# A change to a kernel

A Trainium2 kernel in raw Bass. Each change is traced through the code before it is run; then its result is given, and at the end why.

## The inputs

From the reference program:

~~~python
D_MODEL = 1024
BATCH = 1
SEQ = 512
DEPTH = 2
GRID_W = 64
CTX_LEN = 256
HEAD_DIM = 64
N_HEADS_TOTAL = D_MODEL // HEAD_DIM
A_HEADS = N_HEADS_TOTAL // 2
A_KV_HEADS = A_HEADS // 4
A_REP = A_HEADS // A_KV_HEADS
B_HEADS = N_HEADS_TOTAL // 4
C_HEADS = N_HEADS_TOTAL // 4
DIFF_DIM = HEAD_DIM // 2
WIN_H_MAX = 8
WIN_W = 16
Q_BLOCK = 128
FFN_DIM = ((8 * D_MODEL // 3 + 127) // 128) * 128
ROPE_THETA = 10000.0
EPS = 1e-6
IN_SIZES = (A_HEADS * HEAD_DIM, A_KV_HEADS * HEAD_DIM, A_KV_HEADS * HEAD_DIM,
            B_HEADS * HEAD_DIM, B_HEADS * HEAD_DIM, B_HEADS * HEAD_DIM,
            C_HEADS * HEAD_DIM, C_HEADS * HEAD_DIM, C_HEADS * HEAD_DIM)
IN_COLS = A_HEADS * HEAD_DIM + 2 * A_KV_HEADS * HEAD_DIM + 3 * B_HEADS * HEAD_DIM + 3 * C_HEADS * HEAD_DIM
CHUNK = 64
QBLOCK = 128
MIX_WIDTH = D_MODEL
CONV_WIDTH = MIX_WIDTH // 4
CONV_K = 3
ATT_WIDTH = (MIX_WIDTH - CONV_WIDTH) // 2
DSA_HEADS = ATT_WIDTH // HEAD_DIM
ROPE_DIM = HEAD_DIM // 4
def setup_inputs(seed=0):
    out = dict(first_inputs(seed))
    for name, value in second_inputs(seed + 1).items():
        if name != "x":
            out[name + "_2"] = value
    return out
def setup_inputs(seed=0):
    import zlib
    import numpy as np
    out = dict(_drawn_inputs(seed))
    spreads = {}
    factors = {'b_ada': 3.048,
     'g_norm1': 8.0,
     'gq_a': 8.0,
     'gk_a': 8.0,
     'gq_b': 8.0,
     'gk_b': 8.0,
     'rpb_b': 8.0,
     'gq_c': 8.0,
     'gk_c': 8.0,
     'lambda_q1': 8.0,
     'lambda_k1': 8.0,
     'lambda_q2': 8.0,
     'lambda_k2': 6.825,
     'g_subln': 21.672,
     'g_norm2': 8.0,
     'conv_b': 8.0,
     'rel_bias_2': 3.241}
    for name, (base, spread) in spreads.items():
        noise = np.random.default_rng([zlib.crc32(name.encode()), seed]).standard_normal(out[name].shape)
        drawn = base * np.exp(spread * noise) if base else spread * noise
        out[name] = __import__('jax').numpy.asarray(drawn.astype(out[name].dtype))
    for name, factor in factors.items():
        out[name] = (out[name] * factor).astype(out[name].dtype)
    return out
~~~

## The kernel

This version passes the check below. Parts that the changes do not touch are left out, as marked.

~~~python
import math
from contextlib import ExitStack
import numpy as np
import concourse.bass as bass
from concourse import mybir
F32 = mybir.dt.float32
F32R = mybir.dt.float32r
I32 = mybir.dt.int32
ALU = mybir.AluOpType
ACT = mybir.ActivationFunctionType
AX = mybir.AxisListType
P = 128
D = 1024
KT = D // P
SEQ = 512
CTX = 256
MEM = 256
DEPTH = 2
# ... lines 19 to 23 left out
FT = FFN // P
# ... lines 25 to 35 left out
AHEAD = 2
# ... lines 37 to 45 left out
def constant_arrays():
# ... lines 47 to 51 left out
    pair = np.zeros((P, P), np.float32)
# ... lines 53 to 87 left out
def weight_chunks():
    chunks, ids = [], {}
    def add(key, name, layer, k0, nk, pieces):
        ids.setdefault(key, []).append(len(chunks))
        chunks.append((name, layer, k0, nk, pieces))
# ... lines 93 to 100 left out
                add(("qkv", s, l), "w_in", l, 0, KT, tile["pieces"])
# ... lines 102 to 114 left out
    for l in range(DEPTH):
        for tile in mixer_tiles():
            add(("mix_in", l), "w_in_2", l, 0, KT, tile["pieces"])
# ... lines 118 to 125 left out
        for step in ffn_steps(GROUPS_2, 1):
            if step[0] == "up":
                _, g, j, _ = step
                add(("ff", l), "w_ff1_2", l, 0, KT, cols((GROUPS_2[g][0] + j) * P))
            else:
                _, g, n = step
# ... lines 132 to 137 stand in the diff
    l = key[2]
# ... lines 139 to 148 stand in the diff
GROUPS_1 = [(0, 8), (8, 8), (16, 6)]
GROUPS_2 = [(0, 8), (8, 8), (16, 8), (24, 8)]
def ffn_steps(groups, parts):
    steps = []
    for g in range(len(groups) + 1):
        if g < len(groups):
            steps += [("up", g, j, part) for j in range(groups[g][1]) for part in range(parts)]
# ... lines 156 to 174 left out
        tiles.append(dict(kind="v", col=n * P, pieces=[(0, P, c)]))
# ... lines 176 to 182 left out
    before = [m for m in range(j) if m % 2 == j % 2 and ("blk" in tiles[m] or is_value(tiles[m]))]
# ... lines 184 to 186 left out
    t.append(dict(kind="qk", slot=6, rope=2, scale=1.0, pieces=[(32 * j, 32, 1536) for j in range(4)]))
    t.append(dict(kind="dv", pieces=[(0, 64, 1216), (64, 64, 1568)]))
    t += [dict(kind="qk", slot=m, rope=0, scale=0.125, pieces=[(0, P, 768 + P * m)]) for m in range(3)]
    t.append(dict(kind="qk", slot=3, rope=0, scale=1.0, pieces=[(0, 64, 1152), (64, 64, 1152)]))
# ... lines 191 to 195 left out
CHUNKS, IDS = weight_chunks()
INDEX_STEPS = [(t, h) for t in (3, 2, 1) for h in range(8)]
INDEX_FIRST = 4
ROUNDS = {3: (1, 1, 1, 3, 3, 3, 4), 2: (4, 4, 4, 4), 1: (4, 4, 4, 4)}
ROUND_STEPS = [(t, sum(ROUNDS[t][:i]), n) for t in (3, 2, 1) for i, n in enumerate(ROUNDS[t])]
def index_logits(step, half):
    pair = 2 * (step - INDEX_FIRST) + half - 1 if step < INDEX_FIRST + 3 else step - INDEX_FIRST + 2 if half == 0 else -1
# ... lines 203 to 209 left out
def build(nc, A, out, counts):
# ... lines 211 to 216 left out
    def mark(name, key, by=1):
        totals[name] = totals.get(name, 0) + by
        assert (name, key) not in marked, (name, key)
        marked.add((name, key))
        counts[name, key] = totals[name]
        return sems[name], by
    def at(name, key):
        if strict:
            return sems[name], counts[name, key]
        return sems[name], counts.get((name, key), 1)
    marked = set()
    strict = bool(counts)
    with ctx:
        def sb(name, shape, dt=F32, where=ctx):
            return where.enter_context(nc.sbuf_tensor(name, shape, dt))
        XT = sb("x_t", [P, KT, SEQ])
        CT = sb("ctx_t", [P, KT, CTX])
        HH = sb("h_hi", [P, KT, SEQ], F32R)
        HL = sb("h_lo", [P, KT, SEQ], F32R)
# ... lines 236 to 240 left out
        WORK = sb("work", [P, 4 * 768])
        PACK = sb("const_sb", [P, 8 * P + 64 + 2 + 6 + 1])
        PRM = sb("params", [P, NGRP, P])
        MOD = sb("mod", [P, DEPTH, 48, 2])
# ... lines 245 to 250 left out
        EPSC = sb("eps_cols", [P, 4])
# ... lines 252 to 259 left out
        TOK = sb("tok_stats", [P, 11, 4])
        WARM = sb("table_warm", [P, 16])
        PS = ctx.enter_context(nc.psum_tensor("psum", [P, 8, 512], F32))
# ... lines 263 to 293 left out
        PT = sb("probs_t", [P, 2, 12 * P], where=ph)
# ... lines 295 to 350 left out
        def row_pieces(name):
            c0, n = PCOL[name]
            view = ROW_VIEWS[name] if name in ROW_VIEWS else A[name].rearrange("l (r p) -> (l r) p", p=P)
            a = c0
            while a < c0 + n:
# ... lines 356 to 362 stand in the diff
        def _(sp):
            def rest_of_rows():
# ... lines 365 to 368 left out
                for i, name in enumerate(("lambda_q1", "lambda_k1", "lambda_q2", "lambda_k2")):
                    for l in range(DEPTH):
                        sp.dma_start(LAMV[:, l, i, :], A[name][l:l + 1, :].broadcast_to([P, 32])).then_inc(
                            *mark("lam_in", "last" if (i, l) == (3, DEPTH - 1) else (name, l), 16))
                sp.dma_start(RELC[:, :], bass.AP(A["rel_reversed"].tensor, 0, [[0, P], [REL_SIZE, 12]]),
                             allow_slow_non_contiguous=True).then_inc(*mark("rows_in", "rel_const", 16))
            for i in range(4):
# ... lines 376 to 379 left out
                sp.dma_start(WA[:, i, :, :], w).then_inc(*mark(f"ada_in{i}", "first", 16))
            def table(l, n):
                if n == 0:
                    if l == 0:
                        sp.wait_ge(*at("first_used", ADA_FIRST - 1))
                    else:
                        sp.wait_ge(*at("h_hi", (("n1", "c", l), 0)))
# ... lines 387 to 399 left out
            for c, (name, layer, k0, nk, pieces) in enumerate(CHUNKS):
# ... lines 401 to 409 left out
                if c >= NRAW:
                    sp.wait_ge(*at("w_used" if CHUNKS[c - NRAW][0] == "w_ada" else "w_lo", c - NRAW))
# ... lines 412 to 436 left out
        def lin_bank(i):
            return i % 4
        RMS = [(kind, s, l) for l in range(DEPTH) for kind in ("n1", "n2") for s in streams(l if kind == "n2" else 0)]
        def tok(S):
            return TOK[:, RMS.index(S), 0:TOKENS[S[1]] // P]
        LN_MEAN, LN_VAR, LN_STD, LN_SHIFT = (TOK[:, len(RMS) + i, :] for i in range(4))
# ... lines 443 to 450 left out
        def lo_on_pool(S, k):
            return S[0] in ("ln2", "ln3") and k % 4 != 3
        def ada_last(S, i):
            return [(l, b) for l, b, j in ada_beside(S, i) if j == 3] if i >= 0 else []
        def attention_plan_1(stream, layer):
            nt = TOKENS[stream] // P
# ... lines 457 to 459 left out
            steps, turns, groups = [], [], []
# ... lines 461 to 491 left out
        def attention_plan_2(layer):
            steps, turns, groups = [], [], []
# ... lines 494 to 515 left out
        def attention_plan_3(layer):
            steps, turns, groups = [], [], []
            for t in range(4):
                qc = slice(t * P, (t + 1) * P)
                for pair in range(2):
                    lanes = [[(MQ[:, 4 * pair + 2 * lane + i, qc], MK[:, 4 * pair + 2 * lane + i, :]) for i in range(2)]
                             for lane in range(2)]
                    steps.append(dict(lanes=lanes, nk=MEM, adds=[[], []], mix=None))
                    v = [[MV[:, i, 512 * pair + P * e:512 * pair + P * e + P] for i in range(2)] for e in range(4)]
                    turns.append(dict(parts=[(len(steps) - 1, 0), (len(steps) - 1, 1)], v=v, t=t, group=len(groups)))
# ... lines 526 to 532 stand in the diff
                u["after"] = u["parts"][-1][0]
                u["nk"] = steps[u["after"]]["nk"]
                u["last"] = q == len(turns) - 1 or turns[q + 1]["group"] != u["group"]
                u["first"] = q == 0 or turns[q - 1]["group"] != u["group"]
                for i, lane in u["parts"]:
                    steps[i]["turn"] = q
            att["after"] = {u["after"]: q for q, u in enumerate(turns)}
            att["ends"] = {u["after"]: u["group"] for u in turns if u["last"]}
            for q, u in enumerate(turns):
# ... lines 542 to 607 left out
            k = att["groups"][o]["tile"]
# ... lines 609 to 612 left out
        def diff_out(att, o):
            k0 = 0 if att["S"][1] == "x" else SEQ
            return QK[:, 3 + att["groups"][o]["tile"], k0:k0 + att["nt"] * P]
        def att_scaled(att):
            if att["S"][0] == "att3":
                return ACC[:, :].rearrange("p (k c) -> p k c", c=P)
            return ACC[:, 0:att["nt"] * P]
        def out_bank(att, o):
            return 6 if att["one_out"] else 6 + o % 2
        @block.gpsimd
# ... lines 623 to 631 stand in the diff
            def short_conv(l):
                for m in range(2):
                    cb, cc, ch = (QK2[:, 13 + 2 * i + m, :] for i in range(3))
                    tap_of = QK2[:, 4, :]
                    for i in range(3):
                        pool.wait_ge(*at("raw_copied", (("mix_in", l), 8 + 2 * i + m)))
# ... lines 638 to 646 left out
            for c, (name, _, _, nk, _) in enumerate(CHUNKS):
                if c in norms:
                    S = norms[c]
                    for k in range(KT):
                        if lo_on_pool(S, k):
                            pool.wait_ge(*at("h_hi", (S, k)))
                            nc.gpsimd.tensor_tensor(HL[:, k, :], XT[:, k, :], HH[:, k, :].bitcast(F32),
                                                    ALU.subtract).then_inc(*mark("h_lo_pool", (S, k)))
# ... lines 655 to 666 left out
        def _(pe):
            def product(out_ap, lhs, rhs, nk, normed=None, amid=None, ready=None):
                for k in range(nk):
                    if k == 4 and amid is not None:
                        amid()
                    if ready is not None:
                        pe.wait_ge(*ready(k))
                    if normed is not None:
                        pe.wait_ge(*at("h_lo_pool" if lo_on_pool(normed, k) else "h_lo", (normed, k)))
# ... lines 676 to 679 left out
            def weights(c):
                w = (WH[:, c % NSPLIT], WL[:, c % NSPLIT])
                pe.wait_ge(*at("w_lo", c))
                return w
            def tile_t(c, out_ap, acts, T, nk=KT, normed=None, amid=None, ready=None):
                w = weights(c)
# ... lines 686 to 691 stand in the diff
                        b = (2 * i + half) % 4
                        if 2 * i + half >= 4:
# ... lines 694 to 704 left out
            def tok_rows(bank, column):
                for t in range(column.shape[1]):
                    m = pe.matmul(PS[:, bank, t * P:(t + 1) * P], column[:, t:t + 1].broadcast_to([P, P]), IDENT, start=True,
                                  stop=True)
                return m
            def rms_stat(S):
# ... lines 711 to 715 left out
                tok_sum(ACC, TOKENS[S[1]] // P, bank, 0).then_inc(*mark("stat_done", S))
            def spread(S):
                pe.wait_ge(*at("tok_rstd", S))
                tok_rows(7, tok(S)).then_inc(*mark("rstd_spread", S))
            def ln_shift(ln, S):
                pe.wait_ge(*at("resid", (S, 0 if ln[0] != "ln3" else KT * (len(GROUPS_2) - 1))))
                pe.matmul(PS[:, ln_bank(ln) + 2, :], MEAN.broadcast_to([P, P]), XT[:, 0, :], start=True, stop=True).then_inc(*mark("shift_done", ln))
# ... lines 723 to 735 left out
            def ada(S, i, before):
                for l, b, j in ada_beside(S, i):
# ... lines 738 to 742 left out
                    ada_product(7, lambda k: w[:, k, :], 2, 2 * j, 2 * j, KT).then_inc(*mark("w_used", c))
# ... lines 744 to 748 left out
                return m
            def project(S, tiles, cs, T, rots, normed, beside=lambda i, half: None, ready=None):
# ... lines 751 to 761 stand in the diff
                        aux_bank_free(S, tiles, j)
                        pe.matmul(PS[:, 4 + j % 2, 0:T], BLK[tiles[j]["blk"]], SQ[j % 2][:, 0:T], start=True,
                                  stop=True).then_inc(*mark("blk_done", (S, j)))
                    if 0 <= j < n and is_value(tiles[j]):
                        pe.wait_ge(*at("raw_copied", (S, j)))
                        aux_bank_free(S, tiles, j)
                        if S[0] == "mix_in" and j > INDEX_FIRST:
                            pe.wait_ge(*at("idx_relu", (S[1], len(INDEX_STEPS) - 1)))
                        elif S[0] == "mix_in":
# ... lines 771 to 773 left out
                    if 0 <= j < n and tiles[j]["kind"] == "qk" and tiles[j]["rope"] is not None:
                        if "blk" in tiles[j]:
                            pe.wait_ge(*at("qk_step", (S, j, "norm")))
# ... lines 777 to 785 left out
            def out_ready(att):
                S, groups = att["S"], att["groups"]
                def ready(k):
# ... lines 789 to 801 left out
            def attend(att, before=(), before_turn=(), before_value=(), beside=None):
                S, steps, turns, groups, PTt = att["S"], att["steps"], att["turns"], att["groups"], att["PT"]
# ... lines 804 to 916 left out
            def ffn(S, cs, T, groups, parts, normed, ln=None, before_last=None):
                up = 0
                down = 0
                for n, step in enumerate(ffn_steps(groups, parts)):
                    if step[0] == "up":
                        if up >= 4:
                            if parts == 2:
# ... lines 924 to 930 stand in the diff
                        if down >= 4:
                            pe.wait_ge(*at("resid", (S, down - 4)))
                        if m == 0:
                            pe.wait_ge(*at("hid_lo", (S, groups[g][0] + groups[g][1] - 1)))
                        tile_t(cs[n], PS[:, 4 + down % 4, 0:T], (GH[:, g % 2], GL[:, g % 2]), T, groups[g][1])
# ... lines 936 to 940 left out
            def layer_norm(S, mem_tiles=None):
                b = ln_bank(S)
                if mem_tiles is not None:
                    mem_tiles([0])
                pe.wait_ge(*at("sum_step", ((S, "mean"), "total")))
                tok_sum(ACC, 4, b + 3, 0)
                pe.wait_ge(*at("sum_step", ((S, "var"), "total")))
                tok_sum(RSTD, 4, b + 3, 4).then_inc(*mark("stat_done", S))
                if mem_tiles is not None:
                    mem_tiles([1])
# ... lines 951 to 957 stand in the diff
                pe.wait_ge(*at("ada_rows", (0, b)))
                ada_turn(FIRST_ROW, lambda n: PS[:, 4, 8 * b + 2 * n:8 * b + 2 * n + 2]).then_inc(*mark("first_turned", b))
# ... lines 960 to 967 left out
            def first_block(b):
                pe.wait_ge(*at(f"ada_in{b}", "first"))
# ... lines 970 to 995 left out
                    project(("qkv", s, l), qkv_tiles(s, l), IDS["qkv", s, l], TOKENS[s], {0: PAIR, 2: PAIR}, ("n1", s, l))
# ... lines 997 to 999 left out
                        S, n = ("qkv", "x", l), len(qkv_tiles("x", l))
# ... lines 1001 to 1017 left out
            for l in range(DEPTH):
                def logits(step, half):
                    if 1 <= step < 4 and half == 0:
                        pair = step - 1
# ... lines 1022 to 1025 left out
                        pe.matmul(PS[:, 4 + pair % 2, :], FLIP, TBK[:, 2 * pair:2 * pair + 2, :], start=True, stop=True).then_inc(
                            *mark("rel_flipped", (l, pair)))
                    for n in index_logits(step, half):
                        t, h = INDEX_STEPS[n]
                        if n == 0:
                            pe.wait_ge(*at("rope_step", (("mix_in", l), 2, "sum")))
                            pe.wait_ge(*at("v_copied", (("mix_in", l), 3)))
# ... lines 1033 to 1041 left out
                project(("mix_in", l), mixer_tiles(), IDS["mix_in", l], SEQ, {0: HALF_D, 2: HALF_I},
                        ("ln3", l - 1) if l else None, logits, None if l else lambda k: at("h_lo", ("x", k)))
                att = attention_plan_2(l)
                S, n = ("mix_in", l), len(mixer_tiles())
# ... lines 1046 to 1074 left out
            for i in (0, 2, 4, 6, 1, 3, 5, 7):
                for k in range(4):
                    if i < 2:
                        pe.wait_ge(*at("x_ready", (("ln3", DEPTH - 1), 4 * i + k)))
# ... lines 1079 to 1082 left out
        def _(act):
            def split(c):
                nk = CHUNKS[c][3]
                act.wait_ge(*at(f"w_loaded{c % NRAW}", c))
                if c >= NSPLIT:
                    act.wait_ge(*at("w_used", c - NSPLIT))
                nc.scalar.activation(WH[:, c % NSPLIT, 0:nk, :], RAW[:, c % NRAW, 0:nk, :], ACT.Copy).then_inc(
                    *mark("w_hi", c))
            def gain_rows():
                for l in range(DEPTH):
                    for i, name in enumerate(GAINS):
                        c = PCOL["gains"][0] + l * len(GAINS) + i
                        w = A[name].shape[1]
# ... lines 1096 to 1104 stand in the diff
                warmed.append(n)
                nc.scalar.activation(WARM[:, n:n + 1], EPSC[:, 0:1], ACT.Sqrt)
            def square(S, tile, k, ready):
                act.wait_ge(*ready)
                if k >= 4:
                    act.wait_ge(*at("sum_step", (S, max(k - 4, 1))))
                nc.scalar.activation(SQ4[k % 4][:, 0:tile.shape[1]], tile, ACT.Square).then_inc(*mark("sq_ready", (S, k)))
            def rms_std(S):
# ... lines 1113 to 1119 stand in the diff
                        *mark("h_hi", (S, k)))
            def project(S, tiles, cs, T, dst, off, beside=lambda i, half: None):
                n = len(tiles)
                for i in range(n + 1):
                    beside(i - 1, 0)
                    if i < n:
                        split_ahead(cs[i])
                        beside(i - 1, 1)
                        t = tiles[i]
                        ps = PS[:, lin_bank(i), 0:T]
                        act.wait_ge(*at("w_used", cs[i]))
# ... lines 1131 to 1141 left out
                    if 0 <= j < n and "blk" in tiles[j]:
                        act.wait_ge(*at("blk_done", (S, j)))
                        if j >= 2 and "blk" in tiles[j - 2]:
                            act.wait_ge(*at("qk_step", (S, j - 2, "norm")))
                        nc.scalar.activation(TMP[j % 2][:, 0:T], PS[:, 4 + j % 2, 0:T], ACT.Sqrt,
                                             bias=EPSC[:, 0:1], scale=1.0 / (64, 32)[tiles[j]["blk"]]).then_inc(
                                                 *mark("blk_std", (S, j)))
            def beside_residual(S, down, n, T, x, rms=None, ln=None, first=None):
                def one(k):
# ... lines 1151 to 1154 left out
                    if first is not None:
                        act.wait_ge(*at("resid", (S, down + k)))
                        nc.scalar.activation(HH[:, k, :], x[:, k, :], ACT.Copy).then_inc(*mark("h_hi", (first, k)))
# ... lines 1158 to 1172 left out
            def attend(att):
                S, steps, turns, groups, PTt = att["S"], att["steps"], att["turns"], att["groups"], att["PT"]
# ... lines 1175 to 1186 left out
                for i in range(len(steps) + 5):
# ... lines 1188 to 1191 left out
                    for block in ada_last(S, i - 1):
                        act.wait_ge(*at("w_used", IDS["ada", block[0], block[1], 3][0]))
# ... lines 1194 to 1202 left out
                    if i < len(steps):
                        st = steps[i]
                        for lane in range(2):
                            act.wait_ge(*at("neg_max", (S, i, lane)))
                            if st["free"][lane] is not None:
# ... lines 1208 to 1210 left out
                                else:
                                    act.wait_ge(*at("group_turned", (S, turns[j]["fills"][-1][0])))
# ... lines 1213 to 1248 left out
            def ffn(S, cs, T, l, groups, parts, x, rms=None, ln=None, first=None):
# ... lines 1250 to 1260 left out
                def hidden_hi(q):
                    g, j = place[q]
                    act.wait_ge(*at("prod_ready", (S, q)))
                    if g >= 2 and j == 0:
                        act.wait_ge(*at("w_used", downs[g - 2]))
                    nc.scalar.activation(GH[:, g % 2, j, 0:T], mid(MG, q, T), ACT.Copy).then_inc(
                        *mark("hid_hi", (S, q)))
                up = 0
                for n, step in enumerate(steps):
# ... lines 1270 to 1277 left out
                    act.wait_ge(*at("w_used", cs[n]))
                    if q >= mids(T):
                        act.wait_ge(*at("hid_lo", (S, q - mids(T))))
                    if parts == 2:
                        i = part * FT + q
                        nc.scalar.activation(mid((MU, MG)[part], q, T), PS[:, lin_bank(up), 0:T], ACT.Identity,
                                             bias=prm("conv_b", l * 2 * FT + i),
# ... lines 1285 to 1295 left out
                    else:
                        nc.scalar.activation(mid(MU, q, T), PS[:, lin_bank(up), 0:T], ACT.Relu).then_inc(
                            *mark("mid_ready", (S, up)))
                        if q >= 1:
                            hidden_hi(q - 1)
# ... lines 1301 to 1307 stand in the diff
                act.wait_ge(*at("tok_var", S))
                nc.scalar.activation(LN_STD, LN_VAR, ACT.Sqrt, bias=EPSC[:, 1:2]).then_inc(*mark("tok_std", S))
                if cs is not None:
                    evict(0)
                name = S[0]
                for k in range(KT):
                    if cs is not None:
                        split_ahead(cs[k + 2])
                        evict(k + 1)
                    act.wait_ge(*at("norm_mid", (S, k)))
                    nc.scalar.activation(XT[:, k, :], XT[:, k, :], ACT.Identity, bias=prm(name + "_b_2", S[1] * KT + k),
                                         scale=prm(name + "_g_2", S[1] * KT + k)).then_inc(*mark("x_ready", (S, k)))
                    if S != ("ln3", DEPTH - 1):
                        act.wait_ge(*at("x_ready", (S, k)))
                        nc.scalar.activation(HH[:, k, :], XT[:, k, :], ACT.Copy).then_inc(*mark("h_hi", (S, k)))
# ... lines 1323 to 1343 left out
            def first_squares(s):
                S, x = ("n1", s, 0), XT if s == "x" else CT
                for k in range(KT):
                    if s == "c" and k < 4:
                        m = KT - 4 + k
                        act.wait_ge(*at("sum_step", (("n1", "x", 0), m if m < KT - 1 else "total")))
# ... lines 1350 to 1354 left out
            rms_std(("n1", "x", 0))
            rms_std(("n1", "c", 0))
            first_row(2)
            first_row(3)
            for c in range(AHEAD):
                split(c)
# ... lines 1361 to 1367 stand in the diff
                        act.dma_start(RPB_PAD, RPBR[:, :].unsqueeze(1).broadcast_to([120, 64, P])).then_inc(
                            *mark("pad_written", "rpb", 16))
                if l == 0:
                    act.wait_ge(*at("param_step", "lam_sum"))
                    nc.scalar.activation(LAM[:, :, 0:2], LAM[:, :, 2:4], ACT.Exp).then_inc(*mark("param_act", "lam_exp"))
                for s in streams(l):
# ... lines 1374 to 1380 stand in the diff
                            act.dma_start(MEMN[:, i, :], A["mem_2"][0, i * P:(i + 1) * P, :]).then_inc(
                                *mark("mem_in", "last" if i else 0, 16))
                        act.dma_start(POSI, A["positions_2"][0:1, :].broadcast_to([P, SEQ])).then_inc(
                            *mark("tab_in", "pos", 16))
                    ffn(("ffn", s, l), IDS["ffn", s, l], TOKENS[s], l, GROUPS_1, 2, XT if s == "x" else CT,
                        rms=("n1", s, l + 1) if l + 1 < DEPTH else None, first="x" if l == DEPTH - 1 else None)
            for l in range(DEPTH):
# ... lines 1388 to 1391 left out
                def beside(step, half):
                    for n in index_logits(step, half):
                        t = INDEX_STEPS[n][0]
                        act.wait_ge(*at("idx_done", (l, n)))
                        if n >= 2:
                            act.wait_ge(*at("idx_step", (l, n - 2)))
                        nc.scalar.activation(TMP[n % 2][:, 0:(t + 1) * P], PS[:, 4 + n % 2, 0:(t + 1) * P],
                                             ACT.Relu).then_inc(*mark("idx_relu", (l, n)))
                project(("mix_in", l), mixer_tiles(), IDS["mix_in", l], SEQ, QK2, 0, beside)
# ... lines 1401 to 1405 left out
                def evict(n):
                    act.wait_ge(*at("w_used", IDS[kv][n]))
# ... lines 1408 to 1411 left out
                layer_norm(("ln1", l), IDS[kv], evict)
                for n in range(KT + 2, 2 * KT + 1):
                    if n < 2 * KT:
                        split_ahead(IDS[kv][n])
                    evict(n - 1)
                for n in range(KT):
                    split_ahead(IDS["mem_q", l][n])
                    act.wait_ge(*at("w_used", IDS["mem_q", l][n]))
                    nc.scalar.activation(MQ[:, n, :], PS[:, lin_bank(n), :], ACT.Copy, scale=1.0 / 16).then_inc(
# ... lines 1421 to 1429 stand in the diff
                    *mark("out_copied", i))
                if i % 2:
                    act.wait_ge(*at("out_copied", i))
# ... lines 1433 to 1436 left out
        def _(dve):
# ... lines 1438 to 1440 left out
            def lo(name, key, out_ap, full, hi):
                nc.vector.tensor_tensor(out_ap, full, hi.bitcast(F32), ALU.subtract).then_inc(*mark(name, key))
# ... lines 1443 to 1460 left out
            def norm(S, src, T, gain, bias):
                dve.wait_ge(*at("rstd_spread", S))
                for k in range(KT + 1):
                    if k < KT:
                        if k >= 2:
                            dve.wait_ge(*at("h_lo", (S, k - 2)))
                        nc.vector.scalar_tensor_tensor(TMP[k % 2][:, 0:T], src[:, k, 0:T], gain(k), PS[:, 7, 0:T],
                                                       ALU.mult, ALU.mult).then_inc(*mark("norm_mid", (S, k)))
                    if k:
                        j = k - 1
                        dve.wait_ge(*at("h_hi", (S, j)))
                        nc.vector.scalar_tensor_tensor(HL[:, j, 0:T], TMP[j % 2][:, 0:T], bias(j),
                                                       HH[:, j, 0:T].bitcast(F32), ALU.add, ALU.subtract).then_inc(
                                                           *mark("h_lo", (S, j)))
            def project(S, tiles, cs, T, dst, off, tables, v_dst, beside=lambda i, half: None):
                n = len(tiles)
                rotated = []
                for i in range(n + 2):
                    beside(i - 1, 0)
                    j = i - 1
                    if 0 <= j < n and "blk" in tiles[j]:
# ... lines 1482 to 1487 left out
                        nc.vector.scalar_tensor_tensor(q, q, HG[:, S[2], t["gain"]:t["gain"] + 1], r, ALU.mult,
                                                       ALU.mult).then_inc(*mark("qk_step", (S, j, "norm")))
# ... lines 1490 to 1511 left out
            def residual(S, n, c, ps, k, T, x, gate, scale, prev=None):
                dve.wait_ge(*at("w_used", c))
# ... lines 1514 to 1520 left out
            def beside_residual(S, n, k, T, x, rms=None, ln=None, first=None):
# ... lines 1522 to 1526 left out
                if first is not None:
                    for m in ((k - 2,) if 2 <= k < KT - 1 else range(KT - 3, KT) if k == KT - 1 else ()):
                        dve.wait_ge(*at("h_hi", (first, m)))
# ... lines 1530 to 1547 left out
            def attend(att):
                S, steps, turns, groups, PTt = att["S"], att["steps"], att["turns"], att["groups"], att["PT"]
                prob = att["prob"]
                w = att["nt"] * P
                for i in range(len(steps) + 5):
# ... lines 1553 to 1597 left out
                        nc.vector.tensor_copy(sub_stats(att, o), PS[:, turn_bank(b), 0:2 * att["nt"]]).then_inc(
                            *mark("sub_taken", (S, b)))
                    q = att["after"].get(i - 1)
                    if q is not None:
                        for b, a, chunks, who in turns[q]["fills"]:
                            if who == "pt_copied_dve":
# ... lines 1604 to 1607 left out
                                nc.vector.tensor_copy(PTt[:, q % 2, a * P:a * P + n], PS[:, turn_bank(b), 0:n]).then_inc(
# ... lines 1609 to 1658 left out
            def angle(i):
# ... lines 1660 to 1663 left out
                r, turns = ROPE2[:, i, :], WORK[:, 2048:2560]
# ... lines 1665 to 1675 left out
            def ffn(S, cs, T, l, groups, parts, x, gate, rms=None, ln=None, first=None, before_last=None):
# ... lines 1677 to 1693 left out
                up = down = 0
                for n, step in enumerate(ffn_steps(groups, parts)):
# ... lines 1696 to 1714 left out
                    if parts == 2:
# ... lines 1716 to 1718 left out
                        dve.wait_ge(*at("mid_ready", (S, up)))
                        own("conv_step", (S, up, "before"), nc.vector.scalar_tensor_tensor(
                            m[:, 1:T], ps[:, 0:T - 1], prm("conv_w", i), m[:, 1:T], ALU.mult, ALU.add))
                        nc.vector.scalar_tensor_tensor(
                            m[:, 0:T - 1], ps[:, 1:T], prm("conv_w", i + 4 * FT), m[:, 0:T - 1],
                            ALU.mult, ALU.add).then_inc(*mark("conv_step", (S, up, "after")))
# ... lines 1725 to 1740 left out
            def layer_norm(S):
                b = ln_bank(S)
                dve.wait_ge(*at("stat_done", S))
                own("tok_step", (S, "mean"), nc.vector.tensor_copy(LN_MEAN, PS[:, b + 3, 0:4]))
                own("tok_step", (S, "square"), nc.vector.tensor_tensor(LN_VAR, LN_MEAN, LN_MEAN, ALU.mult))
                nc.vector.tensor_tensor(LN_VAR, PS[:, b + 3, 4:8], LN_VAR, ALU.subtract).then_inc(*mark("tok_var", S))
                dve.wait_ge(*at("tok_std", S))
                own("tok_rstd", S, nc.vector.reciprocal(LN_STD, LN_STD))
                nc.vector.tensor_tensor(LN_SHIFT, LN_MEAN, LN_STD, ALU.mult).then_inc(*mark("tok_mean", S))
                def low(k):
                    if S != ("ln3", DEPTH - 1) and not lo_on_pool(S, k):
                        dve.wait_ge(*at("h_hi", (S, k)))
                        lo("h_lo", (S, k), HL[:, k, :], XT[:, k, :], HH[:, k, :])
                dve.wait_ge(*at("rstd_spread", S))
                for k in range(KT):
# ... lines 1756 to 1762 stand in the diff
                low(KT - 2)
                low(KT - 1)
# ... lines 1765 to 1817 left out
            for S in (("n1", "x", 0), ("n1", "c", 0)):
                for k in range(KT):
                    if S[1] == "c" and k == 1:
                        dve.wait_ge(*at("stat_done", ("n1", "x", 0)))
# ... lines 1822 to 1828 left out
            for l in range(DEPTH):
                for s in ("c", "x"):
# ... lines 1831 to 1840 left out
                    nt = TOKENS[s] // P
                    project(("qkv", s, l), qkv_tiles(s, l), IDS["qkv", s, l], TOKENS[s], QK, SEQ if si else 0, ROPE,
                            lambda t: VN[:, t0:t0 + nt, t["col"]:t["col"] + P])
# ... lines 1844 to 1854 left out
                for s in streams(l):
# ... lines 1856 to 1859 left out
                    ffn(("ffn", s, l), IDS["ffn", s, l], TOKENS[s], l, GROUPS_1, 2, x,
                        lambda k: MOD[:, l, 40 + k, si:si + 1], rms=("n1", s, l + 1) if l + 1 < DEPTH else None,
                        first="x" if l == DEPTH - 1 else None, before_last=turn_mem if l == DEPTH - 1 else None)
            for l in range(DEPTH):
                def beside(step, half):
                    if 2 <= step < 5 and half == 0:
                        pair = step - 2
                        ps = PS[:, 4 + pair % 2, :].rearrange("p (h c) -> p h c", h=2)
                        dve.wait_ge(*at("rel_flipped", (l, pair)))
                        nc.vector.tensor_copy(TBK[:, 2 * pair:2 * pair + 2, 0:P], ps[:, :, 0:P]).then_inc(
                            *mark("bias_step", ("rel_low", l, pair)))
                        nc.vector.tensor_tensor(TBK[:, 2 * pair:2 * pair + 2, P:2 * P], ps[:, :, P:2 * P],
                                                CAUSAL.unsqueeze(1).broadcast_to([P, 2, P]), ALU.add).then_inc(
                                                    *mark("bias_step", ("rel", l, pair)))
                    if step == INDEX_FIRST and half == 0:
                        dve.wait_ge(*at("v_copied", (("mix_in", l), 3)))
                        own("idx_step", (l, "weights"), nc.vector.tensor_scalar(IW[:, :, :], DV[:, :, 64:72], 8.0 ** -0.5,
                                                                               None, ALU.mult))
                    for n in index_logits(step, half):
                        t, h = INDEX_STEPS[n]
                        nk = (t + 1) * P
                        sc = DMASK[:, t, 0:nk]
                        w = IW[:, t, h:h + 1]
                        dve.wait_ge(*at("idx_relu", (l, n)))
                        if h == 0:
                            ins = nc.vector.tensor_scalar(sc, TMP[n % 2][:, 0:nk], w, None, ALU.mult)
                        else:
                            ins = nc.vector.scalar_tensor_tensor(sc, TMP[n % 2][:, 0:nk], w, sc, ALU.mult, ALU.add)
                        own("idx_step", (l, n), ins)
                        if h == 7:
                            last = DMASK[:, t, t * P:nk]
                            own("idx_step", (l, t, "causal"), nc.vector.tensor_tensor(last, last, CAUSAL, ALU.add))
                    if half == 0 and index_rounds(step) is not None:
                        t, r0, nr = index_rounds(step)
                        sc = DMASK[:, t, 0:(t + 1) * P]
                        for r in range(r0, r0 + nr):
                            own("idx_step", (l, t, r, "max"), nc.vector.max(TOP8[:, :], sc))
                            own("idx_step", (l, t, r, "out"), nc.vector.match_replace(sc, TOP8[:, :], sc, TAKEN))
                        if r == TOPK // 8 - 1:
                            own("idx_step", (l, t, "mask"), nc.vector.tensor_scalar(sc, sc, TAKEN / 2, NEG, ALU.is_gt,
                                                                                   ALU.mult))
                    if step == 2 and half == 0:
                        nc.vector.tensor_copy(DMASK[:, 0, 0:P], CAUSAL).then_inc(*mark("bias_step", ("first", l)))
                project(("mix_in", l), mixer_tiles(), IDS["mix_in", l], SEQ, QK2, 0, ROPE2,
                        lambda t: DV[:, :, :] if t["kind"] == "dv" else VN2[:, :, t["col"]:t["col"] + P], beside)
# ... lines 1905 to 1943 left out
~~~

## The check

Each version is built for the chip and then run in the instruction-level simulator with its race detector on. The run must end, and the outputs must be finite and agree with the reference within bounds. A version can fail by a data race, a semaphore race, a deadlock, NaN or inf, wrong values, a read of memory that it has not written, or a refusal by the build. The simulator fills memory that was never written with NaN and refuses most reads of bytes that still belong to an earlier tile. The race detector takes semaphore waits and drains, with what follows from them, as order. Queue order serves between TensorE's matmuls and transposes, except in the row-tile case below; on another engine it does not order a compute instruction's write after an earlier compute instruction's read, whatever the distance. It also counts as data races, when nothing orders them, two engines on one PSUM bank and 32-partition quadrant, reads included; two matmuls from different row tiles of one tiling mode into one bank and quadrant; and two Pool instructions in which different Q7 cores both read or both write the same 16 partitions, the cores being counted from each operand's start partition. A wait on an engine's compute instruction covers its earlier compute instructions. Most reads of SBUF or PSUM bytes last written under another tensor's name are refused, padding included.

## Change 1, to the kernel above

~~~diff
--- before.py
+++ after.py
@@ -132,6 +132,7 @@
                 add(("ff", l), "w_ff2_2", l, GROUPS_2[g][0], GROUPS_2[g][1], cols(n * P))
     return chunks, ids
 ADA_FIRST = 4
+ADA_LAST = 36
 def ada_beside(key, step):
     if key[0] != "att" or key[1] != "x":
         return []
@@ -139,10 +140,8 @@
     parts = [(l, b, j) for b in range(ADA_FIRST, 12) for j in range(4)]
     if l == 0:
         parts += [(1, b, j) for b in range(ADA_FIRST) for j in range(4)]
-        pair = step if step < 12 else step // 2 + 6 if step % 2 == 0 else len(parts)
-    else:
-        pair = step // 2 if step % 2 == 0 else len(parts)
-    return parts[2 * pair:2 * pair + 2]
+    pair = step - ADA_LAST + len(parts) // 2
+    return parts[2 * pair:2 * pair + 2] if pair >= 0 else []
 def streams(layer):
     return ("x", "c")[:DEPTH - layer]
 TOKENS = {"x": SEQ, "c": CTX}
@@ -356,7 +355,7 @@
                 b = min(c0 + n, (a // P + 1) * P)
                 yield a, PROWS[a % P:a % P + b - a, a // P, :], view[a - c0:b - c0, :]
                 a = b
-        ROPE_LAG, BIAS_LAG = (8, 1), 8
+        ROPE_LAG, BIAS_LAG = (8, 2), 8
         def wide(slot):
             return slot.rearrange("p k c -> p (k c)").rearrange("p (k n) -> p k n", n=4 * P)
         @block.sync
@@ -526,7 +525,7 @@
                     groups.append(dict(tile=4 * pair, diff=None))
             return finish_plan(("att3", layer), steps, turns, groups, PT3, 1)
         def finish_plan(S, steps, turns, groups, PTt, nt):
-            att = dict(one_out=bool(ada_beside(S, 0)), ada_bank={}, S=S, steps=steps, turns=turns, groups=groups, PT=PTt, nt=nt)
+            att = dict(one_out=S[:2] == ("att", "x"), ada_bank={}, S=S, steps=steps, turns=turns, groups=groups, PT=PTt, nt=nt)
             att["wide"] = any(st["nk"] > 512 for st in steps)
             att["prob"] = PROBS[768 if att["wide"] else 512]
             for q, u in enumerate(turns):
@@ -623,9 +622,9 @@
         def _(pool):
             norms = {}
             for l in range(DEPTH):
-                norms[IDS["ff", l][AHEAD]] = ("ln2", l)
+                norms[IDS["ff", l][AHEAD + 1]] = ("ln2", l)
                 if l + 1 < DEPTH:
-                    norms[IDS["mix_in", l + 1][AHEAD]] = ("ln3", l)
+                    norms[IDS["mix_in", l + 1][AHEAD + 1]] = ("ln3", l)
             def own(name, key, ins):
                 ins.then_inc(*mark(name, key))
                 pool.wait_ge(*at(name, key))
@@ -686,6 +685,16 @@
                 product(out_ap, lambda a, k: w[a][:, k, :], lambda b, k: acts[b][:, k, 0:T], nk, normed, amid, ready).then_inc(
                     *mark("w_used", c))
             H = (HH, HL)
+            def first_tiles(cs, T, normed):
+                ws = [weights(c) for c in cs[:2]]
+                for k in range(KT):
+                    pe.wait_ge(*at("h_lo_pool" if lo_on_pool(normed, k) else "h_lo", (normed, k)))
+                    for i, w in enumerate(ws):
+                        for n, (a, b) in enumerate(((0, 0), (0, 1), (1, 0))):
+                            m = pe.matmul(PS[:, lin_bank(i), 0:T], w[a][:, k, :], H[b][:, k, 0:T], start=(k == 0 and n == 0),
+                                          stop=(k == KT - 1 and n == 2))
+                        if k == KT - 1:
+                            m.then_inc(*mark("w_used", cs[i]))
             def turn_in(S, ns):
                 for i in ns:
                     for half in range(2):
@@ -751,11 +760,14 @@
                 n = len(tiles)
                 for i in range(n + 2):
                     beside(i - 1, 0)
-                    if i < n:
+                    if i == 0 and normed is not None:
+                        first_tiles(cs, T, normed)
+                    elif i == 1 and normed is not None:
+                        beside(0, 1)
+                    elif i < n:
                         if i >= 4:
                             pe.wait_ge(*at("raw_copied", (S, i - 4)))
-                        tile_t(cs[i], PS[:, lin_bank(i), 0:T], H, T, normed=None if i else normed,
-                               amid=lambda: beside(i - 1, 1), ready=None if i else ready)
+                        tile_t(cs[i], PS[:, lin_bank(i), 0:T], H, T, amid=lambda: beside(i - 1, 1), ready=None if i else ready)
                     j = i - 1
                     if 0 <= j < n and tiles[j]["kind"] == "qk" and "blk" in tiles[j]:
                         pe.wait_ge(*at("raw_squared", (S, j)))
@@ -924,7 +936,10 @@
                                 pe.wait_ge(*at("conv_step", (S, up - 4, "after")))
                             else:
                                 pe.wait_ge(*at("mid_ready", (S, up - 4)))
-                        tile_t(cs[n], PS[:, lin_bank(up), 0:T], H, T, normed=None if up else normed)
+                        if up == 0:
+                            first_tiles(cs, T, normed)
+                        elif up > 1:
+                            tile_t(cs[n], PS[:, lin_bank(up), 0:T], H, T)
                         up += 1
                     else:
                         _, g, m = step
@@ -951,7 +966,7 @@
                 pe.wait_ge(*at("tok_rstd", S))
                 tok_rows(b + 2, LN_STD).then_inc(*mark("rstd_spread", S))
                 pe.wait_ge(*at("tok_mean", S))
-                tok_rows(b + 1, LN_SHIFT).then_inc(*mark("mean_spread", S))
+                tok_rows(b + 3, LN_SHIFT).then_inc(*mark("mean_spread", S))
                 if mem_tiles is not None:
                     mem_tiles([2, 3])
             def first_turn(b):
@@ -1096,9 +1111,13 @@
                         to = PROWS[c % P:c % P + 1, c // P, :].rearrange("p (r w) -> p r w", w=w)
                         act.dma_start(to, A[name][l:l + 1, :].unsqueeze(1).broadcast_to([1, P // w, w])).then_inc(
                             *mark("gains_in", "last" if (l, i) == (DEPTH - 1, len(GAINS) - 1) else (name, l), 16))
+            split_early = set()
             def split_ahead(c):
-                if c + AHEAD < len(CHUNKS) and CHUNKS[c + AHEAD][0] != "w_ada":
+                if c + AHEAD < len(CHUNKS) and CHUNKS[c + AHEAD][0] != "w_ada" and c not in split_early:
                     split(c + AHEAD)
+            def split_beside_norm(c):
+                split_ahead(c)
+                split_early.add(c)
             warmed = []
             def warm_sqrt():
                 n = len(warmed)
@@ -1113,7 +1132,8 @@
                 act.wait_ge(*at("stat_done", S))
                 nc.scalar.activation(tok(S), rms_sums(S), ACT.Sqrt, bias=EPSC[:, 0:1]).then_inc(
                     *mark("tok_std", S))
-            def norm(S, T, bias):
+            def norm(S, T, bias, first):
+                split_beside_norm(first)
                 for k in range(KT):
                     act.wait_ge(*at("norm_mid", (S, k)))
                     nc.scalar.activation(HH[:, k, 0:T], TMP[k % 2][:, 0:T], ACT.Identity, bias=bias(k)).then_inc(
@@ -1301,7 +1321,9 @@
                         if q == total - 1:
                             hidden_hi(q)
                     up += 1
-            def layer_norm(S, cs=None, evict=None):
+            def layer_norm(S, cs=None, evict=None, first=None):
+                if first is not None:
+                    split_beside_norm(first)
                 if cs is not None:
                     split_ahead(cs[0])
                     split_ahead(cs[1])
@@ -1361,7 +1383,7 @@
             for l in range(DEPTH):
                 for s in ("c", "x"):
                     T, x = TOKENS[s], XT if s == "x" else CT
-                    norm(("n1", s, l), T, lambda k: MOD[:, l, k, int(s == "c"):int(s == "c") + 1])
+                    norm(("n1", s, l), T, lambda k: MOD[:, l, k, int(s == "c"):int(s == "c") + 1], IDS["qkv", s, l][0])
                     project(("qkv", s, l), qkv_tiles(s, l), IDS["qkv", s, l], TOKENS[s], QK, SEQ if s == "c" else 0)
                     if (s, l) == ("c", 0):
                         act.wait_ge(*at("bias_in", "rpb"))
@@ -1374,7 +1396,8 @@
                     attend(attention_plan_1(s, l))
                     out_proj(("out", s, l), IDS["out", s, l], TOKENS[s], XT if s == "x" else CT, rms=("n2", s, l))
                 for s in streams(l):
-                    norm(("n2", s, l), TOKENS[s], lambda k: MOD[:, l, 24 + k, int(s == "c"):int(s == "c") + 1])
+                    norm(("n2", s, l), TOKENS[s], lambda k: MOD[:, l, 24 + k, int(s == "c"):int(s == "c") + 1],
+                         IDS["ffn", s, l][0])
                     if l == DEPTH - 1:
                         act.wait_ge(*at("h_lo", (("n2", s, l), KT - 1)))
                         for i in range(2):
@@ -1421,9 +1444,9 @@
                         *mark("raw_copied", (("mem_q", l), n)))
                 attend(attention_plan_3(l))
                 out_proj(("mem_out", l), IDS["mem_out", l], SEQ, XT, ln=("ln2", l))
-                layer_norm(("ln2", l))
+                layer_norm(("ln2", l), first=IDS["ff", l][0])
                 ffn(("ff", l), IDS["ff", l], SEQ, l, GROUPS_2, 1, XT, ln=("ln3", l))
-                layer_norm(("ln3", l))
+                layer_norm(("ln3", l), first=IDS["mix_in", l + 1][0] if l + 1 < DEPTH else None)
             for i in (0, 2, 4, 6, 1, 3, 5, 7):
                 act.wait_ge(*at("out_turned", i))
                 nc.scalar.activation(OUTS[:, i // 2, 512 * (i % 2):512 * (i % 2) + 512], PS[:, OUT_BANK[i], :], ACT.Copy).then_inc(
@@ -1756,7 +1779,7 @@
                     own("norm_step", (S, k), nc.vector.tensor_tensor(XT[:, k, :], XT[:, k, :], PS[:, b + 2, :], ALU.mult))
                     if k == 0:
                         dve.wait_ge(*at("mean_spread", S))
-                    nc.vector.tensor_tensor(XT[:, k, :], XT[:, k, :], PS[:, b + 1, :], ALU.subtract).then_inc(
+                    nc.vector.tensor_tensor(XT[:, k, :], XT[:, k, :], PS[:, b + 3, :], ALU.subtract).then_inc(
                         *mark("norm_mid", (S, k)))
                     if k >= 2:
                         low(k - 2)
~~~

### Trace

1. The hunks in diff order.
   - `ADA_LAST = 36` and `ada_beside`: which attention step carries which pair of modulation products (bank 7, `w_used`).
   - `ROPE_LAG` (8,1) to (8,2): a placement among the sync queue's loads.
   - `one_out`: now tests `S[:2]`.
   - `norms` on Pool: the `h_lo_pool` work moves from chunk `AHEAD` to chunk `AHEAD + 1`.
   - `first_tiles`: new PE code for banks 0 and 1, reading `WH/WL`, `HH/HL`; incs `w_used`.
   - `project` and `ffn` on PE: tiles 0 and 1 come from `first_tiles`.
   - PE `layer_norm`: the mean spread goes to bank b+3 instead of b+1.
   - `split_early`, `split_beside_norm`: the split of chunk first+2 goes ahead of the norm on ACT, in `norm` and `layer_norm`; the callers pass `first`.
   - DVE `layer_norm`: the mean is read from b+3.

2. `ada_beside` by hand. Layer 0 has 8*4 + 4*4 = 48 parts, so 24 pairs, and `pair = step - 12`. Step 11 gives -1 and `[]`, step 12 gives parts 0:2, step 23 gives 22:24, step 35 gives 46:48, step 36 an empty slice. Layer 1 has 32 parts, so `pair = step - 20`, over steps 20 to 35. Each part is issued once and in the old order, so chunk order and `w_used` counts agree. Step -1 gives `[]`.

3. Does the x attention have a step 35? Head counts give 8 heads * 4 tiles / 2 lanes = 16 steps, 4 * 4 / 2 = 8, and 4 * 4 * 2 / 2 = 16, which totals 40. The plan's own lines are left out, but the old schedule already reached step 34 (pair 23 at `34 // 2 + 6`). The ACT loop runs to `len(steps) + 5`, and `ada_last(S, i - 1)` follows the same function. A pair on consecutive steps was the old pattern of steps 0 to 11. `one_out` was true exactly where step 0 had parts, that is for ("att", "x"), so its value is unchanged.

4. Can the later products starve the loads of the `out` chunks? Sync reuses a RAW slot of a `w_ada` chunk after `w_used`. In layer 0 the last product was at step 34 and is now at 35; in layer 1 it was at 30. The line that splits `out` during attention is left out, so this stays a small open risk. Nothing printed makes ACT wait for `out` before step 35.

5. Early split, deadlock question. ACT runs `split(first + 2)` before the first `h_hi`. It waits on `w_loaded` of first+2 and on `w_used` of first+2-NSPLIT. With three or more split slots the latter is at most first-1, the previous stage's last tile, which PE issues without needing this norm. With two slots it would be the first tile itself, and a cycle; the constant is left out. Lookahead `AHEAD = 2` with a tile in use points to three slots, and the interleaved `weights(c) for c in cs[:2]` fits that.

6. Load side. `table(1, 0)` makes sync wait for `h_hi (("n1","c",1), 0)`. With lag 1 the load of first+2 could stand behind that wait, and ACT would now wait for that load before producing the `h_hi`. In the old code ACT split first+1 before the norm, so lag 1 had to place the wait after the load of first+1. By the same placement lag 2 puts it after first+2. Layer 0's lag of 8 lies beyond. The cycle is avoided.

7. Pool. `w_lo` of chunk first+2 now precedes the `h_lo_pool` work, and needs only `w_hi` of first+2, which ACT issues before the layer norm. Then Pool serves k = 0,1,2,4,5,6 before chunk first+3. ACT's split of first+3 comes in `project` or `ffn`, after the `h_hi` it needs nothing more from. Had the old index stayed, Pool would still run; the move frees RAW earlier. No cycle.

8. Double splitting. `split_early.add(c)` is made after the call, and the later `split_ahead(cs[0])` is skipped. Then `split_ahead(cs[1])` splits first+3, so each `w_hi` key is marked once and in order.

9. `first_tiles` arithmetic. k runs 0 to 7, and i 0,1 over banks 0 and 1. Start is at k=0,n=0 and stop at k=7,n=2. The two open accumulation groups lie in different banks; the Trainium skill's PSUM page limits the clearing by a first matmul to its own bank and quadrants, so neither group loses its bits. `w_used` of cs[0] then cs[1] is marked in issue order, and the same skill states that matmuls complete in program order. In `ffn`, up 1 issues nothing but still increments `up`; both `ffn_steps` lists begin with two up steps, matching cs[0:2]. In `project`, i=1 keeps `beside(0, 1)`; the dropped `beside(-1, 1)` was for a step that has no work. For `mix_in` of layer 0, `normed` is None and the old path runs.

10. Is bank 1 free when tile 1 starts after only `h_lo (S, 0)`? For n1 and n2, `h_lo` is on DVE after its earlier evictions, and it waited on ACT's `h_hi`, which follows ACT's own reads. That covers old readers of bank 1. For ln3, bank 1 last held an up tile; its ACT read precedes `hid_lo`, which PE awaited. The layer norm's own bank 1 reader is the one that would collide if b = 0, and it moved to b+3.

11. Bank b+3 in the layer norm. `tok_sum` puts columns 0:8 there, and DVE reads 0:4 and 4:8 before `tok_mean`. PE waits `tok_mean` before `tok_rows(b + 3, LN_SHIFT)`, so the overwrite is ordered. DVE waits `mean_spread` before its first read, at k=0. Tile 3 later writes bank 3 only after PE has awaited `h_lo (S, 7)`, which DVE performs after all eight subtractions. With b = 4 the bank is 7, and later work there waits on stages after the norm.

12. Last ln3 against the output turns. PE begins i = 0,2,4,6 after `x_ready` 0 to 3, while DVE may still read banks b+2 and b+3 for k = 4 to 7. If `OUT_BANK` gave one of these bank b+3, that would be a bank race. The table is left out. Down tiles used banks 4 to 7, which are finished then, so four free banks exist for exactly those four turns; a natural table uses them.

13. Weighing. No printed line yields a failure. The riskiest new access is the mean spread in bank b+3; PE's wait on `tok_mean` closes its start and `h_lo (S, 7)` its reuse, with the output turns resting on a hidden table. A pass is forecast, a bank race being the next most likely.

Verdict before the run: it passes the check (chance of passing: 73 in 100).

### Result

The version passed the check. It also gave the right result on a Trainium2 chip.

## Why change 1 passed

A near version failed with a data race:

~~~text
PsumBankConflict: PSUM bank conflict (core 0): PE WRITE(psum) and the earlier DVE READ(psum) both use PSUM bank 1, partitions 0-31, and nothing orders them: the earlier instruction is DVE instruction #2153 and engine PE is only synchronized with DVE instructions through #2149.
Prior Instruction I-34332 : DVE TensorTensor wait:S[norm_step]>=19 out=[dt.float32@x_t_set+1024:[[4096, 128], [1, 512]]] in=[dt.float32@x_t_set+1024:[[4096, 128], [1, 512]], dt.float32@psum_set+512:[[4096, 128], [1, 512]]] op=AluOpType.subtract  update:S[norm_mid]++1
[cut]
~~~

From that version to this one:

~~~diff
--- before.py
+++ after.py
@@ -967,5 +967,5 @@
                 tok_rows(b + 2, LN_STD).then_inc(*mark("rstd_spread", S))
                 pe.wait_ge(*at("tok_mean", S))
-                tok_rows(b + 1, LN_SHIFT).then_inc(*mark("mean_spread", S))
+                tok_rows(b + 3, LN_SHIFT).then_inc(*mark("mean_spread", S))
                 if mem_tiles is not None:
                     mem_tiles([2, 3])
@@ -1780,5 +1780,5 @@
                     if k == 0:
                         dve.wait_ge(*at("mean_spread", S))
-                    nc.vector.tensor_tensor(XT[:, k, :], XT[:, k, :], PS[:, b + 1, :], ALU.subtract).then_inc(
+                    nc.vector.tensor_tensor(XT[:, k, :], XT[:, k, :], PS[:, b + 3, :], ALU.subtract).then_inc(
                         *mark("norm_mid", (S, k)))
                     if k >= 2:
~~~

The easiest place to break is bank 1 when `first_tiles` opens two tiles at once. Its second tile writes `lin_bank(1)`, bank 1, after the wait for k = 0 alone, while DVE is still subtracting the mean for later k.

The near version kept that mean in `b + 1`. Its message names a PE write against a DVE subtract reading `psum_set+512`, bank 1. `x_t_set+1024` is k = 2. `norm_step` rises 8 per norm, so 19 is k = 2 of the third norm, likely `("ln3", 0)`, which feeds the next `mix_in` project. PE was synchronized only through #2149, likely the k = 0 subtract.

Putting the mean in `b + 3` prevents this. PE waits `tok_mean` before overwriting the sums there. Tile 3, the next writer of bank 3, comes after `first_tiles` has waited for `h_lo` at k = 7, which DVE issues as `low(KT - 1)` after all eight subtractions.

In the kernel before the change, `b + 1` was safe because tile 0 alone waited for all eight k before tile 1 began.

The deciding rule, two engines on one PSUM bank and quadrant unordered, comes from the message; the Trainium skill's PSUM page states it for the chip too.

The trace in hindsight. Steps 10 and 11 decided it: "the one that would collide if b = 0, and it moved to b+3" is the near version's failure, and the `tok_mean` and `h_lo (S, 7)` waits are the right closing lines. The recounts hold: 24 and 16 pairs, steps 12 to 35 and 20 to 35, old last steps 34 and 30. Steps 3 and 4 (attention plan, `out` splits), 5 (`NSPLIT`), 6 (where the lag places the wait) and 12 (`OUT_BANK`) rested on left-out lines or a guess. The pass settles their doubts in the simulator, and the correct chip run agrees. Step 7's claim that the old Pool index would also run is not run.

To carry over. When two output tiles are interleaved over k behind a norm that finishes k by k, check that the second tile's PSUM bank holds nothing the norm still reads; a wait on the first k no longer covers the later reads.
